# A change to a kernel

A Trainium2 kernel in Tile. Each change is traced through the code before it is run; then its result is given, and at the end why.

## The inputs

From the reference program:

~~~python
D_MODEL = 1024
BATCH = 1
SEQ = 512
DEPTH = 2
HEAD_DIM = 64
ATT_HEADS = 6
CONV_GROUPS = 4
RWKV_HEADS = 6
ATT_W = ATT_HEADS * HEAD_DIM
CONV_W = CONV_GROUPS * HEAD_DIM
RWKV_W = RWKV_HEADS * HEAD_DIM
D_MIX = ATT_W + CONV_W + RWKV_W
DIFF_HALF = HEAD_DIM // 2
CONV_K = 3
DECAY_LORA = 64
ICLR_LORA = 64
GATE_LORA = 128
RWKV_SPLITS = (RWKV_W, RWKV_W, RWKV_W, DECAY_LORA, ICLR_LORA, GATE_LORA)
RWKV_COLS = 3 * RWKV_W + DECAY_LORA + ICLR_LORA + GATE_LORA
N_IN = 3 * ATT_W + 3 * CONV_W + RWKV_COLS
D_FF = 4 * D_MODEL
Q_BLOCK = 128
NORM_EPS = 1e-6
GN_EPS = 64e-5
kernel_name = 'hymba_diffattn_shortconv_rwkv7'
_drawn_inputs = setup_inputs
def setup_inputs(seed: int = 0) -> dict:
    key = jax.random.key(seed)
    ks = iter(jax.random.split(key, 32))
    f32 = jnp.float32
    nrm = lambda shape, scale: jax.random.normal(next(ks), shape, f32) * scale
    uni = lambda shape: jax.random.uniform(next(ks), shape, f32)
    L = DEPTH
    return {
        'x': nrm((BATCH, SEQ, D_MODEL), 1.0),
        'norm_mix_g': 1.0 + nrm((L, D_MODEL), 0.02),
        'w_in': nrm((L, D_MODEL, N_IN), D_MODEL ** -0.5),
        'lam_q1': nrm((L, DIFF_HALF), 0.1),
        'lam_k1': nrm((L, DIFF_HALF), 0.1),
        'lam_q2': nrm((L, DIFF_HALF), 0.1),
        'lam_k2': nrm((L, DIFF_HALF), 0.1),
        'subln_g': 1.0 + nrm((L, HEAD_DIM), 0.02),
        'conv_w': nrm((L, CONV_K, CONV_W), CONV_K ** -0.5),
        'shift_mu': uni((L, RWKV_COLS)),
        'rwkv_w0': -6.0 + 5.0 * uni((L, RWKV_W)),
        'rwkv_w_up': nrm((L, DECAY_LORA, RWKV_W), 0.1 * DECAY_LORA ** -0.5),
        'rwkv_a0': nrm((L, RWKV_W), 0.1),
        'rwkv_a_up': nrm((L, ICLR_LORA, RWKV_W), 0.5 * ICLR_LORA ** -0.5),
        'rwkv_g_up': nrm((L, GATE_LORA, RWKV_W), GATE_LORA ** -0.5),
        'rwkv_k_k': 0.85 + nrm((L, RWKV_W), 0.02),
        'rwkv_k_a': 1.0 + nrm((L, RWKV_W), 0.02),
        'rwkv_r_k': nrm((L, RWKV_HEADS, HEAD_DIM), 0.1),
        'lnx_g': 1.0 + nrm((L, RWKV_W), 0.02),
        'lnx_b': nrm((L, RWKV_W), 0.02),
        'w_out': nrm((L, D_MIX, D_MODEL), D_MIX ** -0.5),
        'norm_mlp_g': 1.0 + nrm((L, D_MODEL), 0.02),
        'w_mlp_up': nrm((L, D_MODEL, D_FF), D_MODEL ** -0.5),
        'w_mlp_down': nrm((L, D_FF, D_MODEL), D_FF ** -0.5),
        'final_norm_g': 1.0 + nrm((D_MODEL,), 0.02),
    }
def setup_inputs(seed=0):
    import zlib
    import numpy as np
    out = dict(_drawn_inputs(seed))
    spreads = {}
    factors = {'lam_q1': 4.0,
     'subln_g': 4.887,
     'rwkv_w_up': 8.0,
     'rwkv_a0': 3.852,
     'rwkv_k_k': 5.642,
     'rwkv_k_a': 6.025,
     'lnx_g': 8.0,
     'lnx_b': 7.828,
     'final_norm_g': 2.87}
    for name, (base, spread) in spreads.items():
        noise = np.random.default_rng([zlib.crc32(name.encode()), seed]).standard_normal(out[name].shape)
        drawn = base * np.exp(spread * noise) if base else spread * noise
        out[name] = __import__('jax').numpy.asarray(drawn.astype(out[name].dtype))
    for name, factor in factors.items():
        out[name] = (out[name] * factor).astype(out[name].dtype)
    return out
~~~

## The kernel

This version passes the check below. Parts that the changes do not touch are left out, as marked.

~~~python
import math
from contextlib import ExitStack
import numpy as np
import concourse.bass as bass
import concourse.tile as tile
from concourse import mybir
from concourse._compat import with_exitstack
F32 = mybir.dt.float32
F32R = mybir.dt.float32r
BF16 = mybir.dt.bfloat16
I32 = mybir.dt.int32
U8 = mybir.dt.uint8
AF = mybir.ActivationFunctionType
ALU = mybir.AluOpType
AX = mybir.AxisListType
PSUM = bass.MemoryType.PSUM
L = 2
D = 1024
S = 512
P = 128
NK = D // P
NB = S // P
C = 64
NCH = S // C
HD = 64
ATT_H = 6
EPS = 1e-6
GN_EPS = 64e-5
DECAY = math.exp(-0.5)
N_KG = 4
NG_IN = 26
NG_OUT = 8
NG_UP = 32
NG_DN = 32
K_ORD = (0, 5, 3, 1, 6, 4, 2, 7)
OUT_CUT = (4, 8)
PLAN = ((24, 18, 15, 0, 3, 21, 6, 25, 1, 19, 16, 4, 22, 7, 20, 17, 2, 5, 11, 13, 8, 12, 9, 14, 23, 10),
        (24, 18, 25, 15, 0, 6, 3, 21, 19, 1, 16, 11, 4, 7, 22, 2, 20, 17, 5, 9, 13, 12, 8, 23, 14, 10))
HEAD = (24, 18, 15)
MIX = 3
NUP = 3
SIDE = ("xyxyyyxyyxxyyxxxyyyxxxyyyyxxy",
        "xxxxxyxxyyyyyxyxxyyyyyyxyxyyy")
SIDED = [("f", i) for i in range(1, NK)] + [(k, t) for k in "kbcpne" for t in range(3)] + [(k, i) for k in "zy" for i in range(2)]
OWN = (0, 5)
LO = ("xxxxxxyxyxyyyxxxyyyyyxyxxyyyyyyyxxxxyyyyxyyyyxxyxxxyyyyyyyyyyxxxxyyxxxxxxy",
      "xyxyyxxxyyxxyyxyxxyxyyxyyyyyyxxxyyyxyxyyyyyyyxxxxxyyyyyyyyyyxyxyxxxxyyxxyy")
ORDER = (
# ... lines 49 to 55 left out
         "B m A2 r A S B m B A2 S B r4 m2 B m2 A2 r2 S B2 S2 m r B r2 w m2 B R2 S4 R m3 y A d m S m3 A R S2 A2 R A2 R5 m5 R3 w A3 R2 m3 A y R2 A2 m3 "
         "A R2 A2 R m3 R2 m3 d w y R3 m R2 d S R m4 S m2 S R2 m4 S2 B w y d S5 B m3 B s3 m4 A S R m5 S2 w R A S2 B y A m4 s3 R m S d A m2 B2 A m5 B3 "
         "s2 B2 w S4 s T2 s x S s S s m3 B T d B m s B2 T m4 s B m3 s2 S m3 B2 w S m2 s x m B2 m2 S2 B4 m d s B m5 B w T B m3 s S2 m B2 s2 T2 m4 B2 s "
         "m x d B T m2 B3 s2 w m2 T s m2 x m B s B m2 S T B T s T d S m3 B m2 B s B s2 T w C s2 m4 s B C3 T2 B3 m s3 m5 s B2 m C B y m3 R w y s m3 B2 "
         "m2 R3 d2 B T2 S3 s m3 B S T2 m s3 w s m3 B2 S y S R2 C2 B2 C2 m4 s2 d s C T2 C m2 R B C2 S2 B3 s T m C m2 s5 m4 B3 w B s C B y C s4 m3 B m "
         "d B2 m4 B2 s5 B w B2 m2 S m B3 m2 U S2 m4 S B x d B3 m3 B S B S3 w m B m2 B3 m2 B m S4 m3 B2 m4 B S2 w S B m2 S2 B3 y2 S B3 m S d2 m3 B S "
         "U2 m3 S2 m3 U B S3 B2 w S T B S3 B S T m2 T2 m3 B3 S B T B y T B2 d T2 t T2 m5 B m2 C t w m3 t T m2 y C B T C S T2 d m4 S m t3 T4 m3 w m B "
# ... lines 63 to 80 left out
         "C3 m s2 B S m2 B s2 B m B2 S s w S2 s2 B2 m2 s m T s m s B2 m T2 m4 s2 m y d B m3 w B3 T m4 x B3 d m4 B5 m3 s m3 w m2 s2 m T s2 m5 y B m w "
         "y m3 d2 m3 B2 T2 s T3 s5 B m2 B s3 B T10 s B m3 s4 m2 T m s2 C2 m s3 C T B m2 B4 C w y S C2 B2 S m4 C m2 C B2 S2 d C2 B4 C B m2 w y S2 B2 S "
         "B2 m3 B2 S m d B m3 S3 B S m3 w B S3 m3 B S y S m B2 m S3 d B m B4 m2 B S m S m3 T B S2 B2 S B w B2 m2 y d S m S B T2 m B2 m3 B m3 B m3 T2 "
         "S B3 S2 B T w y B T U d T3 B t U2 B3 t T3 m5 t m2 B3 U2 B S T m5 T3 t3 w B S2 m T m2 T x d T2 m4 T t2 m3 t2 m3 w t V m2 t2 m2 x m2 t2 m2 d "
# ... lines 85 to 91 left out
SLOTS = (
# ... lines 93 to 164 left out
NG = NG_IN + NG_OUT + NG_UP + NG_DN
N_ONE = 4
WHOLE = 5
PT = 1
N_TWO = (NG_UP - N_ONE) // 2
MID = tuple(range(N_ONE)) + tuple(N_ONE + i + N_TWO * j for i in range(N_TWO) for j in range(2))
C_GMIX, C_GMLP, C_SUB, C_CONV, C_MU = 0, 8, 16, 17, 23
C_A0, C_KK, C_KA, C_RK, C_LG, C_LB = 34, 37, 40, 43, 46, 49
C_W0 = 52
N_PRM = 55
K_ID, K_RUN, K_GM, K_LV = 0, 128, 256, 384
K_M16 = K_LV + C
K_BO2 = K_M16 + C
N_CST = K_BO2 + 2
K_CENT, K_BONE = N_CST, N_CST + P
K_CAUS = N_CST + 2 * P
# ... lines 181 to 199 left out
def drive(work, order):
    for run in order.split():
        for _ in range(int(run[1:] or 1)):
            if next(work[run[0]], True) is None:
                raise RuntimeError("a step before what it needs: " + run)
    left = dict(work)
    while left:
        for k in list(left):
            if next(left[k], left) is left:
                del left[k]
class Pool:
    turn, base, table = {}, {}, {}
    def __init__(self, pool, name):
        self.pool, self.name = pool, name
    def tile(self, shape, dtype, tag, name, bufs=1):
        if bufs > 1 and SLOTS[0]:
            key = self.name + "/" + tag
            left = self.table.get(key)
            i = (self.base.get(key, 0) + left.pop() if left else self.turn.get(key, 0)) % bufs
            self.turn[key] = i + 1
            tag, bufs = f"{tag}.{i}", 1
        return self.pool.tile(shape, dtype, tag=tag, bufs=bufs, name=name)
    @classmethod
    def begin(cls, l):
        cls.base = {k: v for k, v in cls.turn.items() if k[:2] != "mp"}
        w = SLOTS[l].split()
        cls.table = {(k if k[:2] != "mp" else f"mp{l}" + k[2:]): [int(c) for c in reversed(v)] for k, v in zip(w[::2], w[1::2])}
    @classmethod
    def end(cls):
        if any(cls.table.values()):
            raise RuntimeError("tiles missing")
        cls.table = {}
@with_exitstack
def tile_trunk(ctx: ExitStack, tc: tile.TileContext, xT, wts, prm_d, cst_d, lora_d, gup_d, lam_d, fin_d, out):
    nc = tc.nc
    act, dve, pool = nc.scalar, nc.vector, nc.gpsimd
    def side(l, k, t):
        return dve if SIDE[l][SIDED.index((k, t))] == "x" else pool
    class Tensor:
        prev = None
        def matmul(self, *a, **k):
            ins = nc.tensor.matmul(*a, **k)
            self.prev = ins.ins
            return ins
        def transpose(self, *a, **k):
            ins = nc.tensor.transpose(*a, **k)
            self.prev = ins.ins
            return ins
    pe = Tensor()
    Pool.turn, Pool.table = {}, {}
    cp = Pool(ctx.enter_context(tc.tile_pool(name="cp", bufs=1)), "cp")
    wp = Pool(ctx.enter_context(tc.tile_pool(name="wp", bufs=2)), "wp")
    ps = Pool(ctx.enter_context(tc.tile_pool(name="ps", bufs=2, space=PSUM)), "ps")
    dp = Pool(ctx.enter_context(tc.tile_pool(name="dp", bufs=2, space=bass.MemoryType.DRAM)), "dp")
    def psum(tag, bufs, name):
        return ps.tile([P, 512], F32, tag=tag, bufs=bufs, name=name)
    prm = [cp.tile([P, N_PRM], F32, tag=f"prm{l}", name=f"prm{l}") for l in range(L)]
    nc.scalar.dma_start(prm[0], prm_d[0])
    x = [cp.tile([P, S], F32, tag=f"x{j}", name=f"x{j}") for j in range(NK)]
    xv = xT.rearrange("(j p) s -> j p s", p=P)
    cst = cp.tile([P, N_CST], F32, tag="cst", name="cst")
    fin = cp.tile([P, NK], F32, tag="fin", name="fin")
    caus = cp.tile([P, S], F32, tag="caus", name="caus")
    ident = cst[:, K_ID:K_ID + P]
    runs = cst[:, K_RUN:K_RUN + P].bitcast(U8)
    exact = cp.tile([P, 2, P], F32R, tag="exact", name="exact")
# ... lines 266 to 268 left out
    fixed = cp.tile([P, 9], F32, tag="ones1", name="ones1")
    ones1, mhalf, gn_eps = [fixed[:, i:i + 1] for i in range(3)]
    dve.memset(ones1, 1.0)
    pool.memset(mhalf, -0.5)
    pool.memset(gn_eps, GN_EPS)
    rr0 = cp.tile([P, NB], F32, tag="rr", bufs=2, name="rr0")
    WB = 3
    lean = [False]
    spare, turn = [None], [0]
    def weights(g, k0=0, k1=NK, home=None):
        for a in range(k0, k1, 4):
            n = min(4, k1 - a)
            turn[0] += 1
            if home is None and spare[0] and turn[0] % (WB + 1) == 0:
                pool_, tags, bufs = spare[0], ("raw4", "whi4", "wlo4"), 1
            else:
                pool_, tags, bufs = wp, ("raw", "whi", "wlo"), WB
            raw = pool_.tile([P, 4, P], F32, tag=tags[0], bufs=bufs, name=f"raw{g}_{a}")
            nc.sync.dma_start(raw[:, :n].rearrange("p k c -> p (k c)"), wts[g, :, a * P:(a + n) * P])
            if home is None:
                hi, lo = [pool_.tile([P, 4, P], F32R, tag=t, bufs=bufs, name=f"w{p}{g}_{a}") for p, t in zip(("hi", "lo"), tags[1:])]
            else:
                hi, lo = home(a)
            act.copy(hi[:, :n], raw[:, :n])
            (pool if a and lean[0] else dve).tensor_tensor(lo[:, :n], raw[:, :n], hi[:, :n].bitcast(F32), ALU.subtract)
            for k in range(n):
                yield hi[:, k], lo[:, k]
    def mm3_steps(out_ps, w, acts, n=NK):
        for k, ((whi, wlo), (ahi, alo)) in enumerate(zip(w, acts)):
            pe.matmul(out_ps, whi, ahi, start=(k == 0), stop=False)
            pe.matmul(out_ps, whi, alo, start=False, stop=False)
            pe.matmul(out_ps, wlo, ahi, start=False, stop=(k == n - 1))
            if k % 2 and k < n - 1:
                yield
    def mm3(out_ps, w, acts, n=NK):
        for _ in mm3_steps(out_ps, w, acts, n):
            pass
    def root_steps(y, x, n, add=None):
        if add is None:
            xx = cp.tile([P, 48], F32, tag="rsx", bufs=3, name="rsx")[:, :n]
            yield dve.tensor_scalar(xx, x, 1.0 / D, EPS, ALU.mult, ALU.add)
        else:
            xx = cp.tile([P, 48], F32, tag="rsx", bufs=3, name="rsx")[:, :n]
            yield pool.tensor_tensor(xx, x, add, ALU.add)
        yield pool.tensor_tensor(y, xx, mhalf.to_broadcast([P, n]), ALU.pow)
    nrm = {}
    def norm_tile(j, key):
        if j == 0:
            acc = wp.tile([P, S], F32, tag="acc", bufs=1, name=f"acc{key}")
            nrm[key] = [acc]
            act.activation(acc, x[j], AF.Square)
        else:
            sq = wp.tile([P, S], F32, tag="sq", bufs=2, name=f"sq{key}_{j}")
            act.activation(sq, x[j], AF.Square)
            dve.tensor_tensor(nrm[key][0], nrm[key][0], sq, ALU.add)
    def scaled(j, gcol, key):
        hi = cp.tile([P, S], F32R, tag=f"ahi{j}", name=f"ahi{key}_{j}")
        lo = cp.tile([P, S], F32R, tag=f"alo{j}", name=f"alo{key}_{j}")
        act.activation(hi, x[j], AF.Identity, scale=gcol)
        dve.scalar_tensor_tensor(lo, x[j], gcol, hi.bitcast(F32), ALU.mult, ALU.subtract)
        return hi, lo
    zero = wp.tile([P, S], BF16, tag="sq", bufs=2, name="zero")
    dve.memset(zero, 0.0)
    idle = psum("at", 2, "idle")
    for _ in range(10):
        pe.matmul(idle, zero[:, :P], zero, start=True, stop=True)
    acts = {}
    drv = [cp.tile([P, 16], F32, tag=f"drv{l}", name=f"drv{l}") for l in range(L)]
    nlam = cp.tile([P, L], F32, tag="nlam", name="nlam")
    def got(d, k):
        while k not in d:
            yield
        return d[k]
    LATE = 2
    def entry(ready, l):
        for j in range(NK - LATE if l else 0, NK):
            yield from got(ready, ("x", j))
            gcol = prm[l][:, C_GMIX + j:C_GMIX + j + 1]
            hi = cp.tile([P, S], F32R, tag=f"ahi{j}", name=f"ahim{l}_{j}")
            lo = cp.tile([P, S], F32R, tag=f"alo{j}", name=f"alom{l}_{j}")
            acts[j] = (hi, lo)
            yield act.activation(hi, x[j], AF.Identity, scale=gcol)
            yield dve.scalar_tensor_tensor(lo, x[j], gcol, hi.bitcast(F32), ALU.mult, ALU.subtract)
    def entry_norm(ready, l):
        for j in range(NK - LATE if l else 0, NK):
            yield from got(ready, ("x", j))
            if j == 0:
                acc = wp.tile([P, S], F32, tag="acc", bufs=1, name="accm0")
                nrm["m0"] = [acc]
                yield act.activation(acc, x[0], AF.Square)
            else:
                acc = nrm[f"m{l}"][0]
                sq = wp.tile([P, S], F32, tag="sq", bufs=2, name=f"sqm{l}_{j}")
# ... lines 362 to 365 left out
    def constants(ready):
# ... lines 367 to 380 left out
        lsum = cp.tile([P, 12], F32, tag="lsum", name="lsum")[:, :2 * L].rearrange("p (a b) -> p a b", b=2)
        yield dve.tensor_reduce(lsum, lpr, AX.X, ALU.add)
        lexp = cp.tile([P, L, 2], F32, tag="lexp", name="lexp")
        yield act.activation(lexp.rearrange("p a b -> p (a b)"), lsum.rearrange("p a b -> p (a b)"), AF.Exp)
        for l in range(L):
            li = 0.8 - 0.6 * math.exp(-0.3 * l)
            yield dve.tensor_tensor(nlam[:, l:l + 1], lexp[:, l, 1:2], lexp[:, l, 0:1], ALU.subtract)
            if l == L - 1:
                ready["nlam"] = True
            yield dve.tensor_scalar(nlam[:, l:l + 1], nlam[:, l:l + 1], 1.0, -li, ALU.mult, ALU.add)
    ov = out.rearrange("(j p) s -> j p s", p=P)
    def last_group(fp, wbase, mids):
        g, H = N_KG - 1, S // 2
        mine = mids[8 * g:8 * g + 8]
        acc = wp.tile([P, S], F32, tag="acc", bufs=1, name="accF")
        act.activation(cp.tile([P, NB], F32, tag="rr", bufs=2, name="rrF")[:, :1], ones1, AF.Sqrt)
        def group(j, home=None):
            return weights(wbase + NG_IN + NG_OUT + NG_UP + 8 * g + j, home=home)
        def evac(j, pt, q):
            w = q.stop - q.start
            dve.tensor_tensor(x[j][:, q], pt[:, :w], x[j][:, q], ALU.add)
            sq = acc if j == 0 else wp.tile([P, S], F32, tag="sq", bufs=2, name=f"sqF{q.start}_{j}")[:, q]
            act.activation(sq, x[j][:, q], AF.Square)
            if 0 < j < NK - 1:
                dve.tensor_tensor(acc[:, q], acc[:, q], sq, ALU.add)
            act.activation(x[j][:, q], x[j][:, q], AF.Identity, scale=fin[:, j:j + 1])
            return sq
        eps = cp.tile([P, 12], F32, tag="lsum", name="epsF")[:, :1]
        dve.memset(eps, EPS)
        eye = fp.tile([P, 4, P], F32R, tag="s1", name="eyeF")[:, 0]
        act.copy(eye, ident)
        def norm(half, sq):
# ... lines 413 to 418 left out
            yy, xt = [cp.tile([P, n], F32, tag=k, bufs=b, name=f"{k}F{half}") for k, b, n in (("rr", 2, NB), ("rsx", 3, 48))]
            yy, xx, t = yy[:, :2], xt[:, :2], xt[:, 24:26]
            hi, lo = [fp.tile([P, 4, P], F32R, tag=k, name=f"r{p}F{half}")[:, 0, :2] for p, k in (("hi", "s2"), ("lo", "s3"))]
# ... lines 422 to 436 left out
            rbs = fp.tile([P, H], F32, tag="c0", bufs=2, name=f"rbs{half}")
            act.copy(rbs, rb[-1][:, :H])
            os_ = []
            for j in range(NK):
                o = fp.tile([P, H], F32, tag=("p1", "p5", "u2", "c1")[j // 2], bufs=2, name=f"o{half}_{j}")
# ... lines 442 to 464 left out
        for j in range(WHOLE, NK):
            both = [fp.tile([P, NK, P], F32R, tag=f"t{p}{j - WHOLE}", name=f"f{p}{j}") for p in ("hi", "lo")]
# ... lines 467 to 480 left out
    for l in range(L):
# ... lines 482 to 486 left out
        with ExitStack() as mx:
            mx.enter_context(tc.manual_schedule())
            mp = Pool(mx.enter_context(tc.tile_pool(name=f"mp{l}", bufs=1)), f"mp{l}")
# ... lines 490 to 498 left out
            ad = mp.tile([P, NCH, P], F32, tag="ad", name=f"ad{l}")
            def tmp(name, tag="tp", bufs=6):
                return mp.tile([P, S], F32, tag=tag, bufs=bufs, name=f"{name}_{l}")
# ... lines 502 to 510 left out
            def piece(g, k):
                a = OUT_CUT[0] if k >= OUT_CUT[0] and NG_IN <= g < NG_IN + NG_OUT else k // 4 * 4
                return g, a, int(k > 0) if g in head and a == 0 else 0
            parts = {g: [mp.tile([P, NK, P], F32R, tag=t, bufs=n, name=f"w{s}{g}_s") for s, t, n in zip(("hi", "lo"), tt, nn_)]
                     for g, tt, nn_ in zip(head, (("qs", "ks"), ("ar", "ab"), ("bq", "kq"), ("qs", "ks")), ((2, 2), (1, 1), (1, 1), (2, 2)))}
            def loads():
# ... lines 517 to 524 left out
                for kind, *o in order:
                    if kind == "w":
                        g, a, _, k0, k1 = o
                        if k0 == 0:
                            whole[g, a] = wp.tile([P, 4, P], F32, tag="raw", bufs=WB, name=f"raw{wbase + g}_{a}")
# ... lines 530 to 538 left out
                    else:
                        if l == 0:
                            yield nc.sync.dma_start(cst, cst_d[:, :N_CST])
                            lamr = mp.tile([P, L, 2, 2, 32], F32, tag="nb", name="lamr")
# ... lines 543 to 548 left out
                            ex = wp.tile([P, 2, P], F32, tag="sq", bufs=2, name="ex")
# ... lines 550 to 553 left out
                        lor = mp.tile([P, 2, 384], F32, tag="bk", name=f"lor{l}")
                        ready["lor"] = lor
                        yield nc.sync.dma_start(lor, lora_d[l])
                        gup = mp.tile([P, 384], F32, tag="nn", name=f"gup{l}")
                        ready["gup"] = gup
                        yield nc.sync.dma_start(gup, gup_d[l])
            def wtile(g, a, s):
                if g in parts:
                    return parts[g][s][:, a:a + 4]
                t = ("hi", "lo")[s]
                return wp.tile([P, 4, P], F32R, tag="w" + t, bufs=WB, name=f"w{t}{wbase + g}_{a}")
            def casts():
                whole = {}
                for g, a, _, k0, k1 in pieces:
                    raw = yield from got(raws, (g, a, k0))
                    if k0 == 0:
                        whole[g, a] = wtile(g, a, 0)
                    hi = his[g, a, k0] = whole[g, a]
                    yield act.copy(hi[:, k0:k1], raw[:, k0:k1])
            def rests(which):
                whole = {}
                for i, (g, a, n, k0, k1) in enumerate(pieces):
                    eng = dve if g in head or LO[l][i - len(first)] == "x" else pool
                    if eng is which:
                        raw = yield from got(raws, (g, a, k0))
                        hi = yield from got(his, (g, a, k0))
                        if k0 == 0:
                            whole[g, a] = wtile(g, a, 1)
                        lo = los[g, a, k0] = whole[g, a]
                        yield eng.tensor_tensor(lo[:, k0:k1], raw[:, k0:k1], hi[:, k0:k1].bitcast(F32), ALU.subtract)
            def passes(out_ps, g, k, operand, first, last):
                at = piece(g, k)
                whi = (yield from got(his, at))[:, k - at[1]]
                ahi, alo = operand
                yield pe.matmul(out_ps, whi, ahi, start=first, stop=False)
                yield pe.matmul(out_ps, whi, alo, start=False, stop=False)
                wlo = (yield from got(los, at))[:, k - at[1]]
                if last:
                    pjs[(g, k) if NG_IN <= g < NG_IN + NG_OUT else g] = out_ps
                yield pe.matmul(out_ps, wlo, ahi, start=False, stop=last)
# ... lines 594 to 615 left out
            def outputs():
                for k0, k1, j in cuts:
                    pt = yield from got(pjs, (NG_IN + j, k1 - 1))
                    if k1 == NK:
                        ready["mixed", j] = True
                    yield dve.tensor_tensor(x[j], pt, x[j], ALU.add)
            def squares():
                for j in range(NK):
                    yield from got(ready, ("mixed", j))
                    yield from norm_steps_of(j, f"f{l}")
            def inputs():
                for j in range(NK):
                    yield from got(ready, ("mixed", j))
                    gcol = pr[:, C_GMLP + j:C_GMLP + j + 1]
                    hi = cp.tile([P, S], F32R, tag=f"ahi{j}", name=f"ahif{l}_{j}")
                    lo = cp.tile([P, S], F32R, tag=f"alo{j}", name=f"alof{l}_{j}")
                    inner[j] = (hi, lo)
                    yield act.activation(hi, x[j], AF.Identity, scale=gcol)
                    yield dve.scalar_tensor_tensor(lo, x[j], gcol, hi.bitcast(F32), ALU.mult, ALU.subtract)
            def norm_steps_of(j, key):
                if j == 0:
                    acc = wp.tile([P, S], F32, tag="acc", bufs=1, name=f"acc{key}")
                    nrm[key] = [acc]
                    yield act.activation(acc, x[j], AF.Square)
                else:
                    sq = wp.tile([P, S], F32, tag="sq", bufs=2, name=f"sq{key}_{j}")
                    yield act.activation(sq, x[j], AF.Square)
                    if j == NK - 1:
                        nrm["all" + key] = True
                    yield side(l, "f", j).tensor_tensor(nrm[key][0], nrm[key][0], sq, ALU.add)
            def inner_norm():
# ... lines 647 to 652 left out
                r = cp.tile([P, NB], F32, tag="rr", bufs=2, name=f"rr{key}")
# ... lines 654 to 658 left out
                rs = cp.tile([P, S], F32, tag="rs", bufs=1, name=f"rs{key}")
                nrm["rs"] = rs
                yield act.copy(rs, rb)
            def norm():
# ... lines 663 to 669 left out
                r = cp.tile([P, NB], F32, tag="rr", bufs=2, name=f"rr{key}")
# ... lines 671 to 676 left out
                rs = cp.tile([P, S], F32, tag="rs", bufs=1, name=f"rs{key}")
                ready["rs"] = rs
                yield act.copy(rs, rb)
            def shifted(g, n, out, name):
                pt = yield from got(pjs, g)
                rs = yield from got(ready, "rs")
                p = mp.tile([P, S + 1], F32, tag="pe1", bufs=2, name=f"p{name}_{l}")
                yield dve.tensor_tensor(p[:, 1:], pt, rs, ALU.mult)
                yield pool.memset(p[:, 0:1], 0.0)
                d = tmp(f"d{name}")
                yield from got(ready, "drv")
                yield act.activation(d, p[:, 1:], AF.Identity, scale=dr[:, n:n + 1])
                yield dve.scalar_tensor_tensor(out, p[:, :S], pr[:, C_MU + n:C_MU + n + 1], d, ALU.mult, ALU.add)
            def rates():
# ... lines 691 to 696 left out
                r = lambda name: mp.tile([P, S], F32R, tag="tp", bufs=6, name=f"{name}{l}")
# ... lines 698 to 705 left out
                ww, wl, wa, wb = [mp.tile([P, 384], F32R, tag=t, name=f"l{t}{l}") for t in ("kt", "vt", "x16", "ee")]
# ... lines 707 to 711 left out
                for t in range(3):
# ... lines 713 to 716 left out
                    w = mp.tile([P, S], F32, tag="lw", bufs=3, name=f"lw{l}_{t}")
                    lw[t] = w
                    yield dve.tensor_tensor_scan(w, runs, pw, 0.0, ALU.mult, ALU.add)
                for t in range(3):
# ... lines 721 to 723 left out
                    a = mp.tile([P, S], F32, tag="av", bufs=3, name=f"av{l}_{t}")
                    av[t] = a
                    yield act.activation(a, pa, AF.Sigmoid, bias=pr[:, C_A0 + t:C_A0 + t + 1])
            def gate():
                raw = yield from got(ready, "gup")
                gup = [mp.tile([P, 384], F32R, tag="gu" + p, name=f"gu{p}{l}") for p in "hl"]
# ... lines 730 to 735 left out
                sgd = [mp.tile([P, S], F32R, tag="sg" + p, name=f"sg{p}{l}") for p in "hl"]
# ... lines 737 to 739 left out
            def mix_out(j, src):
                home, key = (mp, "own") if j in OWN else (cp, "a")
                hi = home.tile([P, S], F32R, tag=f"{key}hi{j}", name=f"mhi{l}_{j}")
                lo = home.tile([P, S], F32R, tag=f"{key}lo{j}", name=f"mlo{l}_{j}")
                mixed[j] = (hi, lo)
                yield act.copy(hi, src)
                yield dve.tensor_tensor(lo, src, hi.bitcast(F32), ALU.subtract)
            def head_stat(prod, key):
                pt = psum("rp", 4, f"phs{key}")
                for b in range(NB):
                    ins = pe.matmul(pt[:, 2 * b:2 * b + 2], prod[:, b * P:(b + 1) * P], bo2, start=True, stop=True)
                yield ins
                return pt[:, :2 * NB]
            HF = (slice(0, C), slice(C, P))
            c3 = lambda ap: ap.rearrange("p (c s) -> p c s", s=C)
            QUADS = [(b, h, q) for b in range(NB) for h, q in ((0, 0), (0, 1), (1, 1), (1, 0))]
            X = lambda h, q: HF[q ^ h]
            def across(out, pt):
                yield act.copy(out[:, :, 0], pt[:, :, 0])
                for q in range(2):
                    yield act.copy(out[HF[q], :, 1], pt[HF[1 - q], :, 1])
            m16 = cst[:, K_M16:K_M16 + C]
            B = 16
            def rwkv_pair(t):
# ... lines 764 to 771 left out
                r2 = cp.tile([P, 3 * NB], F32, tag="rk", bufs=2, name=f"rk{n}")
# ... lines 773 to 778 left out
                dx = mp.tile([P, NCH, C + 1], F32, tag="dx", name=f"dx{n}")
# ... lines 780 to 783 left out
                dc = mp.tile([P, NCH], F32, tag="dc", bufs=2, name=f"dc{n}")
# ... lines 785 to 794 left out
                ar = mp.tile([P, 2, NCH, C], F32, tag="ar", name=f"ar{n}")
                bk = mp.tile([P, 2, NCH, C], F32, tag="bk", name=f"bk{n}")
# ... lines 797 to 800 left out
                nn = mp.tile([P, 2 * NB, C], F32, tag="nn", name=f"nn{n}")
                bq = mp.tile([P, NB, 2, 2, C], F32, tag="bq", name=f"bq{n}")
                kq = mp.tile([P, NB, 2, 2, C], F32, tag="kq", name=f"kq{n}")
# ... lines 804 to 830 left out
                ab = mp.tile([P, NB, 2, 2, C], F32, tag="ab", name=f"ab{n}")
                kt = mp.tile([P, NB, P], F32, tag="kt", name=f"kt{n}")
                vt = mp.tile([P, NB, P], F32, tag="vt", name=f"vt{n}")
                b4 = lambda ap: ap.rearrange("p (b h s) -> p b h s", h=2, s=C)
                def turned(name, src):
                    pt = psum("rp", 4, f"{name}{n}")
                    for b in range(NB):
                        ins = pe.transpose(pt[:, b * P:(b + 1) * P], src(b), ident)
                    yield ins
                    return pt
# ... lines 841 to 850 left out
                phi = mp.tile([P, S], F32R, tag="ty", bufs=2, name=f"pd{n}hi")
                yield act.copy(phi, pd)
                plo = mp.tile([P, S], F32R, tag="ty", bufs=2, name=f"pd{n}lo")
# ... lines 854 to 860 left out
                bon = mp.tile([P, S], F32, tag="bon", name=f"bon{n}")
# ... lines 862 to 875 left out
                zw = mp.tile([P, 2 * NB, 2, C], F32, tag="bk", name=f"zw{n}")
# ... lines 877 to 900 left out
                db = mp.tile([P, NCH, C], F32, tag="rt", name=f"db{n}")
                ptq = mp.tile([P, NCH, C], F32, tag="yi", name=f"pt{n}")
# ... lines 903 to 913 left out
                st = mp.tile([P, NCH, C], F32, tag="nn", name=f"st{n}")
# ... lines 915 to 939 left out
                ysum = mp.tile([P, NB, 2, C], F32, tag="tp", bufs=6, name=f"ysum{n}")
# ... lines 941 to 949 left out
                st_ = cp.tile([P, 2 * NB], F32, tag="ys", bufs=2, name=f"ys{n}")
                yield dve.tensor_reduce(st_, ysq.rearrange("p (i f) -> p i f", f=HD), AX.X, ALU.add)
                ry = cp.tile([P, 2 * NB], F32, tag="ry", bufs=2, name=f"ry{n}")
# ... lines 953 to 966 left out
            def rwkv_inverse(t):
                n = f"{l}_{t}"
                nn = yield from got(ready, ("nn", t))
                nm = mp.tile([P, 2 * NB, C], F32, tag="ee", name=f"nm{n}")
                yield side(l, "n", t).tensor_tensor(nm, nn, m16.unsqueeze(1).to_broadcast([P, 2 * NB, C]), ALU.mult)
                nd = mp.tile([P, 2 * NB, B], F32, tag="nd", name=f"nd{n}")
                yield dve.tensor_reduce(nd, nm.rearrange("p c (i s) -> p c s i", s=B), AX.X, ALU.add)
                dn = dp.tile([NCH, P, B], F32, tag="dn", bufs=2, name=f"dn{n}")
                yield nc.sync.dma_start(dn.rearrange("c p s -> p c s"), nd)
                nb = mp.tile([C, B, B], F32, tag="nb", name=f"nb{n}")
                yield nc.sync.dma_start(nb, dn.rearrange("c (i r) s -> (c i) r s", r=B))
                xb = mp.tile([C, B, B], F32, tag="xb", name=f"xb{n}")
                yield pool.memset(xb, 0.0)
                yield pool.memset(xb.rearrange("p r s -> p (r s)")[:, 0::B + 1], 1.0)
                for k in range(B - 1, 0, -1):
                    m = B - k
                    tt = mp.tile([C, B * B // 4], F32, tag="tt", name=f"tt{n}_{k}")
                    t3 = tt[:, :k * m].rearrange("p (r s) -> p r s", s=m)
                    yield pool.tensor_tensor(t3, nb[:, :k, k:k + 1].to_broadcast([C, k, m]),
                                             xb[:, k:k + 1, k:].to_broadcast([C, k, m]), ALU.mult)
                    yield pool.tensor_tensor(xb[:, :k, k:], xb[:, :k, k:], t3, ALU.add)
                dm = dp.tile([NCH, P, B], F32, tag="dm", bufs=2, name=f"dm{n}")
                yield nc.sync.dma_start(dm.rearrange("c (i r) s -> (c i) r s", r=B), xb)
                xd = mp.tile([P, 2 * NB, B], F32, tag="nd", name=f"xd{n}")
                yield nc.sync.dma_start(xd, dm.rearrange("c p s -> p c s"))
                N8 = 2 * NB
                x16 = mp.tile([P, N8, C], F32, tag="x16", name=f"x16_{n}")
# ... lines 994 to 997 left out
                xs = mp.tile([P, NB, C], F32, tag="nb", name=f"xs{n}")
                for q in HF[::-1]:
                    o = HF[1] if q is HF[0] else HF[0]
                    yield dve.tensor_tensor(xs[o].rearrange("p c (i s) -> p c i s", s=B),
                                            xd[q, 1::2].unsqueeze(2).to_broadcast([C, NB, C // B, B]),
                                            m16[q].rearrange("p (i s) -> p i s", s=B).unsqueeze(1).to_broadcast([C, NB, C // B, B]),
                                            ALU.mult)
                flat = lambda ap: ap.rearrange("p c s -> p (c s)")
                by_head = lambda ap, h: ap.rearrange("p (b h) s -> p b h s", h=2)[:, :, h]
                b3 = lambda ap: ap[:, :NB * C].rearrange("p (b s) -> p b s", s=C)
                lv = cst[:, K_LV:K_LV + C].unsqueeze(1).to_broadcast([P, N8, C])
                ee = mp.tile([P, N8, C], F32, tag="ee", name=f"ee{n}")
                yield side(l, "e", t).tensor_tensor(ee, nn, lv, ALU.mult)
                yi = mp.tile([P, N8, C], F32, tag="yi", name=f"yi{n}")
# ... lines 1012 to 1017 left out
                rt = mp.tile([P, N8, C], F32, tag="rt", name=f"rt{n}")
# ... lines 1019 to 1028 left out
                yj = mp.tile([P, N8, C], F32, tag="yi", name=f"yj{n}")
                yield dve.transpose(flat(yj), flat(x16))
                H = C // 2
                UU = [(slice(q * C, q * C + H), slice(q * C + H, (q + 1) * C)) for q in range(2)]
# ... lines 1033 to 1040 left out
                rt2 = mp.tile([P, N8, H], F32, tag="rt", name=f"rt2{n}")
                h3 = lambda ap: ap[:, :NB * H].rearrange("p (b s) -> p b s", s=H)
                for h in range(2):
                    for q in range(2):
# ... lines 1045 to 1058 left out
            def conv(i):
                def part(g, name):
                    pt = yield from got(pjs, g)
                    rs = yield from got(ready, "rs")
                    r = tmp(f"{name}{i}", "tc", 2)
                    yield dve.tensor_tensor(r, pt, rs, ALU.mult)
                    return r
                cc = yield from part(11 + i, "cc")
                uu = yield from part(13 + i, "uu")
                z = mp.tile([P, S + 2], F32, tag="cz", bufs=1, name=f"cz{l}_{i}")
                yield pool.memset(z[:, 0:2], 0.0)
                yield side(l, "z", i).tensor_tensor(z[:, 2:], cc, uu, ALU.mult)
                bg = yield from part(9 + i, "bg")
                tap = lambda j: pr[:, C_CONV + 2 * j + i:C_CONV + 2 * j + i + 1]
                y0 = tmp(f"cy{i}", "mix", MIX)
                yield act.activation(y0, z[:, 0:S], AF.Identity, scale=tap(0))
# ... lines 1075 to 1078 left out
            def att_pair(t):
                n = f"{l}_{t}"
                qk = []
                for i, nm in enumerate("qk"):
# ... lines 1083 to 1089 left out
                    hi = mp.tile([P, S], F32R, tag="tq", bufs=2, name=f"{nm}hi{n}")
                    yield act.copy(hi, f)
                    lo = mp.tile([P, S], F32R, tag="tq", bufs=2, name=f"{nm}lo{n}")
                    yield dve.tensor_tensor(lo, f, hi.bitcast(F32), ALU.subtract)
                    ds = []
                    for src, part in ((hi, "hi"), (lo, "lo")):
                        d = dp.tile([2, 2, 32, S], F32, tag=f"d{nm}{part}", bufs=2, name=f"d{nm}{part}{n}")
# ... lines 1097 to 1099 left out
                def stacked(h):
                    r = []
                    for i, nm in enumerate("qk"):
                        f = mp.tile([96, 2, S], F32R, tag=f"{nm}s", bufs=2, name=f"{nm}s{n}_{h}")
                        for g, part in enumerate(((0, 0, 1), (0, 1, 0))[i]):
                            yield nc.sync.dma_start(f[32 * g:32 * g + 32].bitcast(F32), qk[i][part][h].rearrange("e p s -> p e s"))
                        r.append(f)
                    return r
# ... lines 1108 to 1111 left out
                v = mp.tile([P, NB, P], F32, tag="v", name=f"v{n}")
# ... lines 1113 to 1117 left out
                ot = mp.tile([P, NB, P], F32, tag="ot", name=f"ot{n}")
                oss = mp.tile([P, 2 * NB], F32, tag="oss", bufs=2, name=f"oss{n}")
                osq = mp.tile([P, HD], F32, tag="osq", name=f"osq{n}")
                s0q = mp.tile([P, 2 * NB], F32, tag="s0q", bufs=2, name=f"s0q{n}")
                for h in range(2):
# ... lines 1123 to 1126 left out
                    for b in range(NB):
                        nk = (b + 1) * P
                        sm = mp.tile([P, 4], F32, tag="sm4", bufs=4, name=f"sm{n}_{h}_{b}")
# ... lines 1130 to 1136 left out
                        for e in range(2):
                            p_ = mp.tile([P, S], F32, tag="pp", bufs=2, name=f"pp{n}_{h}_{b}_{e}")
                            mxx = mp.tile([P, 1], F32, tag="mx", bufs=4, name=f"mx{n}_{h}_{b}_{e}")
# ... lines 1140 to 1158 left out
                        if b == 0:
                            pT = mp.tile([P, NB * (NB + 1) // 2, P], F32, tag="pT", bufs=PT, name=f"pT{n}_{h}")
# ... lines 1161 to 1174 left out
                ro = cp.tile([P, 2 * NB], F32, tag="ro", bufs=2, name=f"ro{n}")
# ... lines 1176 to 1184 left out
                yield from mix_out(t, om)
            work = {"d": loads(), "w": casts(), "x": rests(dve), "y": rests(pool), "m": products(), "o": outputs(),
                    "n": norm(), "g": rates(), "h": gate(), "i": inputs(), "p": squares(), "N": inner_norm()}
            work |= {"e": entry(ready, l), "q": entry_norm(ready, l)}
# ... lines 1189 to 1201 left out
        with ExitStack() as mx:
            fp = mx.enter_context(tc.tile_pool(name=f"fp{l}", bufs=1))
            spare[0] = fp
            RING = 10
            H = S // 2
            mids = []
            rs = nrm["rs"]
            def kept(m):
                i = len(mids)
                hi = fp.tile([P, S], F32R, tag="mh", bufs=RING, name=f"mh{l}_{i}")
                lo = fp.tile([P, S], F32R, tag="ml", bufs=RING, name=f"ml{l}_{i}")
                act.copy(hi, m)
                pool.tensor_tensor(lo, m, hi.bitcast(F32), ALU.subtract)
                mids.append((hi, lo))
            def square(cs, name):
                r = fp.tile([P, S], F32, tag="r", bufs=2, name=f"r{name}")
                for i, c in enumerate(cs):
                    q = slice(i * H, i * H + c.shape[1])
                    dve.scalar_tensor_tensor(r[:, q], c, 0.0, rs[:, q], ALU.max, ALU.mult)
                m = fp.tile([P, S], F32, tag="m", bufs=3, name=f"m{name}")
                act.activation(m, r, AF.Square)
                kept(m)
            def up(i):
                if i < NUP:
                    pt = ups[i]
                else:
                    pt = psum("rp", 4, f"up{l}_{i}")
                    mm3(pt, weights(wbase + NG_IN + NG_OUT + i), acts)
                square([pt], f"{l}_{i}")
            bn, th = {}, {}
            none = cp.tile([P, NB], F32, tag="rr", bufs=2, name=f"none{l}")[:, :1]
            dve.tensor_scalar(none, rs[:, :1], 0.0, None, ALU.is_lt)
            def by_gain(j):
                if j == 0:
                    fp.tile([P, 8], F32, tag="pad0", name=f"pad0_{l}")
                bn[j] = fp.tile([P, 2, H], F32, tag="shi" if j < 4 else "slo", bufs=5, name=f"bn{l}_{j}")
                if j == 4:
                    fp.tile([P, 24], F32, tag="pad1", name=f"pad1_{l}")
                act.activation(bn[j].rearrange("p a s -> p (a s)"), x[j], AF.Identity, scale=pr[:, C_GMLP + j:C_GMLP + j + 1],
                               bias=none)
            def blocks(k):
                b1, b2 = bn[k], bn[k + 4]
                t = [fp.tile([P, 2, H], F32, tag=f"s{2 * (k % 2) + i + 1}", name=f"t{l}_{k}_{i}") for i in range(2)]
                dve.tensor_tensor(t[0][:, 0], b1[:, 1], b1[:, 0], ALU.subtract)
                dve.tensor_tensor(t[0][:, 1], b2[:, 1], t[0][:, 0], ALU.subtract)
                dve.tensor_tensor(t[1][:, 0], b2[:, 1], b1[:, 1], ALU.subtract)
                dve.tensor_tensor(t[1][:, 1], b2[:, 0], t[0][:, 1], ALU.subtract)
                hi, lo = th[k] = [fp.tile([P, 4, H], F32R, tag=f"t{p}{k}", name=f"t{p}{l}_{k}") for p in ("hi", "lo")]
                for i in range(2):
                    u = slice(2 * i, 2 * i + 2)
                    act.copy(hi[:, u], t[i])
                    pool.tensor_tensor(lo[:, u], t[i], hi[:, u].bitcast(F32), ALU.subtract)
            def two(i0, i1):
                n = f"{l}_{i0}"
                wg = wbase + NG_IN + NG_OUT
                def raw(i, a):
                    t = fp.tile([P, 4, P], F32, tag="sraw", bufs=6, name=f"raw{n}_{i}_{a}")
                    nc.sync.dma_start(t.rearrange("p k c -> p (k c)"), wts[wg + i, :, a * P:(a + 4) * P])
                    return t
                def both(src, name):
                    hi, lo = [fp.tile([P, 4, P], F32R, tag=f"s{p}", bufs=5, name=f"s{p}{n}_{name}") for p in ("hi", "lo")]
                    act.copy(hi, src)
                    dve.tensor_tensor(lo, src, hi.bitcast(F32), ALU.subtract)
                    return hi, lo
                def sum_(name, a, b, op):
                    t = fp.tile([P, 4, P], F32, tag=name, name=f"{name}{n}")
                    dve.tensor_tensor(t, a, b, op)
                    return t
                def small(name):
                    return fp.tile([P, H], F32, tag=name, bufs=2, name=f"{name}{n}")
                def product(pt, w, moving, first=True):
                    whi, wlo = w
                    for k in range(4):
                        ahi, alo = moving(k)
                        pe.matmul(pt, whi[:, k], ahi, start=(first and k == 0), stop=False, skip_group_check=True)
                        pe.matmul(pt, whi[:, k], alo, start=False, stop=False, skip_group_check=True)
                        pe.matmul(pt, wlo[:, k], ahi, start=False, stop=(k == 3), skip_group_check=True)
                blk = lambda d, q: lambda k: [p[:, q * H:(q + 1) * H] for p in acts[4 * d + k]]
                smm = lambda q: lambda k: [p[:, q] for p in th[k]]
                pa, pb = [psum("rp", 4, f"p{i}{n}")[:, :H] for i in "ab"]
                pc = psum("at", 2, f"pc{n}")[:, :H]
                c0 = fp.tile([P, S], F32, tag="c0", bufs=2, name=f"c0{n}")
                w11 = raw(i0, 0)
                product(pa, both(w11, "p1"), blk(0, 0))
                p1 = small("p1")
                act.copy(p1, pa)
                w21 = raw(i1, 0)
                w22 = raw(i1, 4)
                s1 = sum_("s1", w21, w22, ALU.add)
                product(pb, both(s1, "p5"), smm(0))
                p5 = small("p5")
                dve.tensor_copy(p5, pb)
                s2 = sum_("s2", s1, w11, ALU.subtract)
                product(pa, both(s2, "p6"), smm(1), False)
                u2 = small("u2")
                act.copy(u2, pa)
                w12 = raw(i0, 4)
                product(pc, both(w12, "p2"), blk(1, 0))
                dve.tensor_tensor(c0[:, :H], pc, p1, ALU.add)
                s3 = sum_("s3", w11, w21, ALU.subtract)
                product(pa, both(s3, "p7"), smm(2), False)
                c1 = small("c1")
                act.copy(c1, pa)
                dve.tensor_tensor(c1, c1, p5, ALU.add)
                s4 = sum_("s4", w12, s2, ALU.subtract)
                product(pb, both(s4, "p3"), blk(1, 1), False)
                dve.tensor_tensor(c0[:, H:], pb, u2, ALU.add)
                square([c0], f"{n}_0")
                product(pa, both(w22, "p4"), smm(3), False)
                square([pa, c1], f"{n}_1")
            def down(h, js):
                g, k0 = h // 2, 4 * (h % 2)
                for j in js:
                    pt = psum("mm", 2, f"dn{l}_{h}_{j}")
                    mm3(pt, weights(wbase + NG_IN + NG_OUT + NG_UP + 8 * g + j, k0, k0 + 4), mids[4 * h:4 * h + 4], 4)
                    dve.tensor_tensor(x[j], pt, x[j], ALU.add)
                    if h == 2 * N_KG - 1 and j < NK - LATE:
                        norm_tile(j, f"m{l + 1}")
            for i in range(N_ONE):
                up(i)
            for j in range(NK):
                by_gain(j)
            for k in range(4):
                down(0, (2 * k, 2 * k + 1))
                blocks(k)
            h, half = 1, 0
            for p in range(N_TWO):
                two(N_ONE + p, N_ONE + N_TWO + p)
                if len(mids) >= 4 * h + 6 and h < 2 * N_KG - 2 * (l == L - 1):
                    down(h, range(4 * half, 4 * half + 4))
                    h, half = h + half, 1 - half
            while h < 2 * N_KG - 2 * (l == L - 1):
                down(h, range(4 * half, 4 * half + 4))
                h, half = h + half, 1 - half
            if l == L - 1:
                last_group(fp, wbase, mids)
            spare[0] = None
        if l + 1 < L:
            acts = [scaled(j, prm[l + 1][:, C_GMIX + j:C_GMIX + j + 1], f"m{l + 1}") for j in range(NK - LATE)]
def _cols(v):
    return np.ascontiguousarray(v.reshape(-1, P).T)
def _layout(inputs):
    a = {k: np.asarray(v) for k, v in inputs.items()}
    xT = np.ascontiguousarray(a["x"].reshape(S, D).T)
    def groups(w):
        k, n = w.shape
        return w.reshape(k // P, P, n // P, P).transpose(2, 1, 0, 3)
# ... lines 1349 to 1361 left out
    for l in range(L):
        prm[l, :, C_GMIX:C_GMIX + 8] = _cols(a["norm_mix_g"][l])
        prm[l, :, C_GMLP:C_GMLP + 8] = _cols(a["norm_mlp_g"][l])
        prm[l, :, C_SUB] = np.tile(a["subln_g"][l], 2)
# ... lines 1366 to 1371 left out
        lora[l, :, 0] = np.tile(a["rwkv_w_up"][l], (2, 1))
        lora[l, :, 1] = np.tile(a["rwkv_a_up"][l], (2, 1))
# ... lines 1374 to 1385 left out
def kernel(**inputs):
    import concourse.bacc as _bacc
    from concourse.bass_utils import run_bass_kernel_spmd as _run
    arrays = _layout(inputs)
    nc = _bacc.Bacc("TRN2", target_bir_lowering=False, num_devices=1, dynamic_dma_scratch_size=1024)
    args = [nc.dram_tensor(n, a.shape, mybir.dt.from_np(a.dtype), kind="ExternalInput").ap() for n, a in arrays.items()]
    args.append(nc.dram_tensor("outT", (D, S), F32, kind="ExternalOutput").ap())
    with tile.TileContext(nc) as tc:
        tile_trunk(tc, *args)
    r = _run(nc, [arrays], core_ids=[0])
    got = r.results[0]["outT"]
    return np.ascontiguousarray(got.T).reshape(1, S, D)
~~~

## The check

Each version is built for the chip and then run in the instruction-level simulator with its race detector on. The run must end, and the outputs must be finite and agree with the reference within bounds. A version can fail by a data race, a semaphore race, a deadlock, NaN or inf, wrong values, a read of memory that it has not written, or a refusal by the build. The simulator fills memory that was never written with NaN and refuses most reads of bytes that still belong to an earlier tile. Tile gives a tile its slot at its first write; tiles of one tag take their slots in the order in which the code first writes them, while other ready work may be reordered; a deadlock over slots is found when the kernel is built. The race detector takes semaphore waits and drains, with what follows from them, as order. Queue order serves between TensorE's matmuls and transposes, except in the row-tile case below; on another engine it does not order a compute instruction's write after an earlier compute instruction's read, whatever the distance. It also counts as data races, when nothing orders them, two engines on one PSUM bank and 32-partition quadrant, reads included; two matmuls from different row tiles of one tiling mode into one bank and quadrant; and two Pool instructions in which different Q7 cores both read or both write the same 16 partitions, the cores being counted from each operand's start partition. A wait on an engine's compute instruction covers its earlier compute instructions. Most reads of SBUF or PSUM bytes last written under another tensor's name are refused, padding included.

## Change 1, to the kernel above

~~~diff
--- before.py
+++ after.py
@@ -163,7 +163,7 @@
          "wp/whi 01201201201201201201201201201201201201201201201201201201201201201201201201 "
          "wp/wlo 01201201201201202102102102102102102102102102102102102102102102102102102102 ")
 NG = NG_IN + NG_OUT + NG_UP + NG_DN
-N_ONE = 4
+N_ONE = 6
 WHOLE = 5
 PT = 1
 N_TWO = (NG_UP - N_ONE) // 2
@@ -1228,7 +1228,7 @@
                     pt = psum("rp", 4, f"up{l}_{i}")
                     mm3(pt, weights(wbase + NG_IN + NG_OUT + i), acts)
                 square([pt], f"{l}_{i}")
-            bn, th = {}, {}
+            bn, th, tb = {}, {}, {}
             none = cp.tile([P, NB], F32, tag="rr", bufs=2, name=f"none{l}")[:, :1]
             dve.tensor_scalar(none, rs[:, :1], 0.0, None, ALU.is_lt)
             def by_gain(j):
@@ -1239,18 +1239,24 @@
                     fp.tile([P, 24], F32, tag="pad1", name=f"pad1_{l}")
                 act.activation(bn[j].rearrange("p a s -> p (a s)"), x[j], AF.Identity, scale=pr[:, C_GMLP + j:C_GMLP + j + 1],
                                bias=none)
-            def blocks(k):
-                b1, b2 = bn[k], bn[k + 4]
-                t = [fp.tile([P, 2, H], F32, tag=f"s{2 * (k % 2) + i + 1}", name=f"t{l}_{k}_{i}") for i in range(2)]
-                dve.tensor_tensor(t[0][:, 0], b1[:, 1], b1[:, 0], ALU.subtract)
-                dve.tensor_tensor(t[0][:, 1], b2[:, 1], t[0][:, 0], ALU.subtract)
-                dve.tensor_tensor(t[1][:, 0], b2[:, 1], b1[:, 1], ALU.subtract)
-                dve.tensor_tensor(t[1][:, 1], b2[:, 0], t[0][:, 1], ALU.subtract)
-                hi, lo = th[k] = [fp.tile([P, 4, H], F32R, tag=f"t{p}{k}", name=f"t{p}{l}_{k}") for p in ("hi", "lo")]
+            def blocks(q):
+                hi, lo = th[q] = [fp.tile([P, 4, H], F32R, tag=f"t{p}{q}", name=f"t{p}{l}_{q}") for p in ("hi", "lo")]
                 for i in range(2):
                     u = slice(2 * i, 2 * i + 2)
-                    act.copy(hi[:, u], t[i])
-                    pool.tensor_tensor(lo[:, u], t[i], hi[:, u].bitcast(F32), ALU.subtract)
+                    t = fp.tile([P, 2, H], F32, tag="c0" if q == 1 else ("s3", "s4")[i], bufs=1 + (q == 1), name=f"t{l}_{q}_{i}")
+                    for k in (2 * i, 2 * i + 1):
+                        b1, b2, o = bn[k], bn[k + 4], t[:, k % 2]
+                        if q == 0:
+                            dve.tensor_tensor(o, b1[:, 1], b1[:, 0], ALU.subtract)
+                        elif q == 1:
+                            dve.tensor_tensor(o, b2[:, 1], tb[0, i][:, k % 2], ALU.subtract)
+                        elif q == 2:
+                            dve.tensor_tensor(o, b2[:, 1], b1[:, 1], ALU.subtract)
+                        else:
+                            dve.tensor_tensor(o, b2[:, 0], tb[1, i][:, k % 2], ALU.subtract)
+                    tb[q, i] = t
+                    act.copy(hi[:, u], t)
+                    dve.tensor_tensor(lo[:, u], t, hi[:, u].bitcast(F32), ALU.subtract)
             def two(i0, i1):
                 n = f"{l}_{i0}"
                 wg = wbase + NG_IN + NG_OUT
@@ -1277,7 +1283,7 @@
                         pe.matmul(pt, whi[:, k], alo, start=False, stop=False, skip_group_check=True)
                         pe.matmul(pt, wlo[:, k], ahi, start=False, stop=(k == 3), skip_group_check=True)
                 blk = lambda d, q: lambda k: [p[:, q * H:(q + 1) * H] for p in acts[4 * d + k]]
-                smm = lambda q: lambda k: [p[:, q] for p in th[k]]
+                smm = lambda q: lambda k: [p[:, k] for p in th[q]]
                 pa, pb = [psum("rp", 4, f"p{i}{n}")[:, :H] for i in "ab"]
                 pc = psum("at", 2, f"pc{n}")[:, :H]
                 c0 = fp.tile([P, S], F32, tag="c0", bufs=2, name=f"c0{n}")
@@ -1321,9 +1327,9 @@
                 up(i)
             for j in range(NK):
                 by_gain(j)
-            for k in range(4):
-                down(0, (2 * k, 2 * k + 1))
-                blocks(k)
+            down(0, range(NK))
+            for q in range(4):
+                blocks(q)
             h, half = 1, 0
             for p in range(N_TWO):
                 two(N_ONE + p, N_ONE + N_TWO + p)
~~~

### Trace

**Step 1. Hunks in order.**
- `N_ONE = 6`: `N_TWO` goes from 14 to (32-6)//2 = 13, and `MID` is rebuilt from both. This touches the order of `mids`, the calls of `up` and `two`, and the turns of the tags `rp`, `at`, `raw`, `whi`, `wlo`.
- `tb = {}`: a new dict of tiles, keyed by (q, i).
- `blocks(q)`: indexed by Winograd term q instead of k. It uses tags `s3`, `s4` (one slot), `c0` (two slots), `thi{q}` and `tlo{q}`; the low part moves from Pool to DVE.
- `smm`: `p[:, k] for p in th[q]` replaces `p[:, q] for p in th[k]`.
- Driver: `down(0, range(NK))` runs whole, then the four `blocks(q)`.

**Step 2. Does the order of `mids` still match `MID`?** `up(0..5)` appends groups 0 to 5. `two(6+p, 19+p)` then appends `c0` (group 6+p) and `[pa, c1]` (group 19+p). `MID` lists 0..5, then 6+i and 19+i in pairs: 6, 19, 7, 20, ..., 18, 31. These are 6+26 = 32 entries, the same sequence. The use of `MID` in `_layout` is left out; the printed definition follows `N_ONE`, so the two sides move together as far as the printed lines show.

**Step 3. Does the loop feed `down` every block once, and does the ring of 10 hold?** The condition is `len(mids) >= 4 * h + 6`.
- p=0: length 8, below 10, no call. p=1: 10, `down(1, 0..3)`. p=2: 12, `down(1, 4..7)`, and h becomes 2.
- p=3: 14 and p=4: 16 do h=2; p=5,6 do h=3; p=7,8 do h=4; p=9,10 do h=5 at 26 and 28.
- p=11: 30 and p=12: 32 do h=6 when l=0. The `while` loop then does both halves of h=7. When l=1 the bound is h<6, and `mids[24:32]` go to `last_group`.

Slots of `mh`/`ml`: p=2 writes mids 10 and 11 into slots 0 and 1, whose mids 0 and 1 were read by `down(0)`, earlier in code. p=4 writes 14 and 15 into slots 4 and 5; mids 4 and 5 were last read at p=2. At the end of l=1, mids 30 and 31 take the slots of 20 and 21, finished at p=10, leaving 24..31 intact. No tile waits for a reader that stands behind its own writer.

**Step 4. `up(3)`, `up(4)`, `up(5)`.** `NUP` stays 3, so the first three take `ups`. Each other call takes one of four `rp` slots, eight k steps of `weights`, three matmuls each, then `square([pt])` evacuates with DVE. Weights are natural groups `wbase+NG_IN+NG_OUT+i`, with the same k order as `raw(i, 0)` and `raw(i, 4)` in `two`, so a group moved from one path to the other reads the same bytes. The bank is evacuated before a later group gets the slot.

**Step 5. Do changed turns upset layer 1's slot table?** The number of `rp`, `at` and `wp` tiles in layer 0 changes. `Pool.begin` sets `base` to the current turn and `tile` takes `(base + left.pop()) % bufs`. The table is therefore relative to the rotation. A different final turn only renames slots cyclically, and their previous tenants all stand earlier in the code. In `weights`, `turn[0] % (WB + 1)` only moves which load uses `raw4`; its tiles are whole and written before they are read.

**Step 6. Are the Winograd terms the same?** Old: T1 = b1[1]-b1[0], T2 = b2[1]-T1, T3 = b2[1]-b1[1], T4 = b2[0]-T2.
New, for k=0: i=0, `t[:, 0]`. q=0 gives T1; q=1 subtracts `tb[0, 0][:, 0]`, which is T1 of k=0; q=2 gives T3; q=3 subtracts `tb[1, 0][:, 0]`, T2 of k=0.
For k=3: i=1, `t[:, 1]`, `tb[0, 1][:, 1]` and `tb[1, 1][:, 1]`, again its own k.
`u = slice(2i, 2i+2)` places k=3 at `hi[:, 3]`. `smm(q)(k)` picks `th[q]` at `[:, k]`, a [128, 256] slice, the same value and width as the old `th[k][:, q]`. All four columns of every `hi` and `lo` are written by i=0 and i=1 before `two` runs.

**Step 7. Is a `t` tile overwritten while `tb` still needs it?** `t(0,0)` is in `s3` and `t(0,1)` in `s4`. Their readers are the ACT copy, the DVE low part and the q=1 subtraction. q=2 asks for `s3` and `s4` next, after those readers in code. `t(1,0)` and `t(1,1)` occupy both `c0` slots until q=3 has read them. q=3 takes `s3`/`s4` again, needing only that q=2's copy and subtraction are finished. `tb[2, i]` and `tb[3, i]` are never read. Then `two` first writes `c0`, `s3` and `s4`, after every old tenant's last reader. Suppose `c0` had been given one slot: `t(1,1)` would wait behind `t(1,0)`, which lives to q=3. `bufs=1 + (q == 1)` gives it two, so that wait does not arise. Same-engine reuse on DVE is ordered by the waits on each tile's accessors rather than by queue position.

**Step 8. The `bn` tiles.** `bn[0..3]` hold four of five `shi` slots, `bn[4..7]` four of five `slo` slots, now through q=3. The first `both` in `two` takes the fifth; the next waits for readers in `blocks`, none of which depends on `two`. `by_gain` reads `x[j]` before `down(0)` adds into `x[j]`, as the code order still says, so moving `down(0)` ahead of `blocks` changes no operand.

**Step 9. Engine and space checks.** The moved subtraction reads two SBUF tensors, both from partition 0, and writes F32R on DVE, as `both` does. The Trainium skill's VectorE page warns of two SBUF inputs starting in different quadrants; these start in the same one. `act.copy(hi[:, u], t)` has [128, 2, 256] on both sides. No tag is new: `s1`..`s4` and each `c0` slot are 2048 B per partition, and `thi`/`tlo` stay at 4096 B, so the sum does not grow. `last_group` reuses `thi0..2` with 8·128·4 = 4096 B after the last `two`; most of its lines are left out.

**Step 10. PSUM.** `product` in `two` is unchanged: `pa`, `pb` and `pc` are separate tiles. The PSUM page's caution about two open groups in one bank is not touched, because the chained `first=False` products keep their old order.

**Step 11. Weighing.** Nothing followed to a failure. The riskiest new access is q=3's read of `tb[1, i]`, which stays alive across q=2; the two `c0` slots, not requested again until `two`, close it. What remains is the unseen use of `MID` and `N_ONE` in the left-out host lines. The forecast is that the version passes.

Verdict before the run: it passes the check (chance of passing: 88 in 100).

### Result

The version passed the check. It also gave the right result on a Trainium2 chip.

## Why change 1 passed

A near version deadlocked:

~~~text
DeadlockException: Deadlock detected!
Tile t0_3_0_4527 (needed by I-4528, InstTensorTensor from kernel.py::1256) is waiting for a slot of tag 'c0' of pool 'fp0' (bufs=2); all of that tag's slots are held by t0_1_0_4503, t0_1_1_4508.
Tile raw74_0_5338 (needed by I-5339, InstDMACopy from kernel.py::287) is waiting for a slot of tag 'raw.0' of pool 'wp' (bufs=1); all of that tag's slots are held by raw70_4_5098.
Tile whi70_4_5100 (needed by I-5102, InstTensorCopy from kernel.py::292) is waiting for a slot of tag 'whi.1' of pool 'wp' (bufs=1); all of that tag's slots are held by whi66_4_4860.
[cut]
~~~

From that version to this one:

~~~diff
--- before.py
+++ after.py
@@ -1244,5 +1244,5 @@
                 for i in range(2):
                     u = slice(2 * i, 2 * i + 2)
-                    t = fp.tile([P, 2, H], F32, tag=("s3", "s4")[i] if q % 2 == 0 else "c0", bufs=1 + q % 2, name=f"t{l}_{q}_{i}")
+                    t = fp.tile([P, 2, H], F32, tag="c0" if q == 1 else ("s3", "s4")[i], bufs=1 + (q == 1), name=f"t{l}_{q}_{i}")
                     for k in (2 * i, 2 * i + 1):
                         b1, b2, o = bn[k], bn[k + 4], t[:, k % 2]
~~~

The most fragile place is the chain through `tb`: `dve.tensor_tensor(o, b2[:, 0], tb[1, i][:, k % 2], ALU.subtract)` writes the q=3 tile while reading the q=1 tile of the same i. So both q=1 tiles must hold their slots until q=3 has been written.

The line that keeps this right is `tag="c0" if q == 1 else ("s3", "s4")[i], bufs=1 + (q == 1)`. The q=3 tile i then needs only the slot of the q=2 tile i, whose readers are its `act.copy` and its low-part subtraction. Neither depends on q=3. The q=1 tiles keep both `c0` slots to themselves until `two` asks for that tag.

In the near version, `if q % 2 == 0 else "c0"` put q=3 on `c0` as well. Its message shows the result: `t0_3_0_4527`, needed by I-4528, waits for `c0`, whose two slots are held by `t0_1_0_4503` and `t0_1_1_4508`. The first is an operand of the very subtraction that would write the waiting tile; the last reader of the second is the q=3 subtraction at i=1, later. The `raw` and `whi` waits listed after it are likely consequences.

The rule comes from the code and the message: a slot is not freed while a reader is outstanding, and here that reader needed the slot.

The trace in hindsight. Step 7 decided it: q=3 on `s3`/`s4` needs only q=2's copy and subtraction, while the q=1 tiles stay in `c0`. The near version shows that two slots fail once q=3 shares the tag.

One statement is false. Step 5: "The number of `rp`, `at` and `wp` tiles in layer 0 changes". For `rp` the printed calls after the mix give 1 + 2·14 = 29 before and 3 + 2·13 = 29 after; only `at` and `wp` change. Its conclusion does not depend on this. Step 8's "now through q=3" is exact only for `bn[4..7]`: `bn[0..3]` are last read at q=2, which does not change its conclusion either.

The counts in steps 2, 3 and 9 recompute as written. Step 2 rested on the left-out use of `MID`, and step 9 partly on left-out `last_group` lines; the passing result settles both doubts.

To carry over. When a change turns values held side by side into a chain where each new tile reads an earlier one, check for every tile whether its slot's current holder is still to be read by the instruction that writes it, or by a later one; count tags as well as slots.
